# A change to a kernel

A Trainium2 kernel in Tile. Each change is traced through the code before it is run; then its result is given, and at the end why.

## The inputs

From the reference program:

~~~python
D_MODEL = 1024
BATCH = 1
SEQ = 1024
DEPTH = 1
DEC_BATCH = 8
DEC_SEQ = 8
PAST_LEN = 8192
PAGE_SIZE = 128
H_A = 4
DK_A = 64
DV_A = 128
GATE_RANK = 16
GATE_TAU = 16.0
GLA_CHUNK = 64
H_B = 4
Q_LORA = 384
KV_LORA = 256
QK_NOPE = 128
QK_ROPE = 64
V_B = 128
ROPE_BASE = 10000.0
Q_BLOCK = 128
MIX_WIDTH = H_A * DV_A + H_B * V_B
D_FF = 2816
CONV_W = 3
EPS = 1e-6
COLS = (H_A * DK_A, H_A * DK_A, H_A * DV_A, H_A * DV_A, GATE_RANK, Q_LORA, KV_LORA, QK_ROPE)
IN_COLS = sum(COLS)
kernel_name = "hymba_gla_mla_convffn_step"
~~~

The reference program's inputs, by name, type and shape:

~~~text
x_prompt: float32 [1, 1024, 1024]
x_sample: float32 [8, 8, 1024]
c_prompt: float32 [1, 1024]
c_sample: float32 [8, 1024]
cache_latent: float32 [1, 640, 128, 256]
cache_krope: float32 [1, 640, 128, 64]
state_gla: float32 [1, 8, 4, 64, 128]
state_conv: float32 [1, 8, 2, 5632]
page_table: int32 [8, 64]
w_ada: float32 [1, 1024, 6144]
b_ada: float32 [1, 6144]
g_pre_mix: float32 [1, 1024]
g_post_mix: float32 [1, 1024]
g_pre_ffn: float32 [1, 1024]
g_post_ffn: float32 [1, 1024]
w_in: float32 [1, 1024, 2256]
w_gla_a2: float32 [1, 16, 256]
b_gla_a: float32 [1, 256]
g_gla_out: float32 [1, 128]
g_mla_q: float32 [1, 384]
g_mla_kv: float32 [1, 256]
w_mla_uq: float32 [1, 384, 768]
w_mla_uk: float32 [1, 256, 4, 128]
w_mla_uv: float32 [1, 256, 4, 128]
g_mla_out: float32 [1, 128]
w_o: float32 [1, 1024, 1024]
w_ffn_up: float32 [1, 1024, 5632]
w_ffn_conv: float32 [1, 3, 5632]
b_ffn_conv: float32 [1, 5632]
w_ffn_down: float32 [1, 2816, 1024]
~~~

## The kernel

This version passes the check below. Parts that the changes do not touch are left out, as marked.

~~~python
from contextlib import ExitStack, contextmanager
from itertools import chain
import numpy as np
import concourse.bass as bass
import concourse.tile as tile
from concourse import mybir
from concourse.masks import make_identity
F32 = mybir.dt.float32
F32R = mybir.dt.float32r
I32 = mybir.dt.int32
U8 = mybir.dt.uint8
AF = mybir.ActivationFunctionType
ALU = mybir.AluOpType
AX = mybir.AxisListType
PSUM = bass.MemoryType.PSUM
DRAM = bass.MemoryType.DRAM
P = 128
D = 1024
# ... lines 19 to 21 left out
T = TP + NS
NTILE = 9
FF = 2816
NCH = FF // P
# ... lines 26 to 29 left out
LAT, RO = 256, 64
KEYS = 1024
GROUPS = ((0, 384), (384, 384), (768, 320))
# ... lines 33 to 82 left out
class Rows:
    def __init__(self, pool, name):
        self.hi = [pool.tile([P, 8, n], F32R, name=f"{name}h{g}") for g, (_, n) in enumerate(GROUPS)]
        self.lo = [pool.tile([P, 8, n], F32R, name=f"{name}l{g}") for g, (_, n) in enumerate(GROUPS)]
    def tile(self, i):
        o = slice(i % 3 * P, i % 3 * P + (64 if i == 8 else P))
        return self.hi[i // 3][:, :, o], self.lo[i // 3][:, :, o]
class Kernel:
# ... lines 91 to 94 left out
    def pool(self, name, bufs=1, **kw):
# ... lines 96 to 99 left out
    def lo(self, out, x, hi, eng=None):
        eng = eng or self.nc.gpsimd
        eng.tensor_tensor(out, x, hi.bitcast(F32), ALU.subtract)
    def split(self, pool, src, shape, tag, eng=None, bufs=None, hi_eng=None, n=None):
        kw = {} if bufs is None else dict(bufs=bufs)
        hi = pool.tile([P] + list(shape), F32R, name=tag + "h", tag=tag + "h", **kw)
        lo = pool.tile([P] + list(shape), F32R, name=tag + "l", tag=tag + "l", **kw)
        if n is not None:
            hi, lo = hi[:, :, 0:n], lo[:, :, 0:n]
        m = src.shape[0]
        h, l = hi[0:m], lo[0:m]
        if hi_eng is None:
            self.nc.scalar.copy(h, src)
        else:
            hi_eng.tensor_copy(h, src)
        self.lo(l, src, h, eng)
        return hi, lo
# ... lines 117 to 126 left out
    def halves(self, pool, ps, tag="rt", bufs=2):
        o = pool.tile([P, T if tag == "big" else D], F32, name=tag, tag=tag, bufs=bufs)[0:64, 0:ps.shape[1]]
# ... lines 129 to 131 left out
    def rstd(self, pool, ms, n, tag="rstd", ms2=None, full=False):
        p = ms.shape[0]
# ... lines 134 to 148 left out
        self.one = cp.tile([1, 1], F32, name="one")
# ... lines 150 to 161 left out
        nc.sync.dma_start(va[16:19], A["g_mla_q"].rearrange("o (c p) -> (o c) p", p=P))
        nc.sync.dma_start(va[20:64], w[0])
        nc.sync.dma_start(va[64:108], w[1])
        nc.sync.dma_start(vb[0:44], w[2])
        nc.sync.dma_start(vb[44:88], A["b_ffn_conv"].rearrange("o (c p) -> (o c) p", p=P))
        self.vt = cp.tile([P, 2, P], F32, name="vt")
        ps = pp.tile([P, 4, P], F32, name="tps", tag="T", bufs=2)[:, 0:2]
        nc.tensor.transpose(ps[:, 0, :], va, self.ident)
        nc.tensor.transpose(ps[:, 1, :], vb, self.ident)
        nc.vector.tensor_copy(self.vt, ps)
        self.g_pre = self.vt[:, 0, 0:8]
        self.g_ffn = self.vt[:, 0, 8:16]
        self.g_q = self.vt[:, 0, 16:19]
        self.cw0 = self.vt[:, 0, 20:64]
        self.cw1 = self.vt[:, 0, 64:108]
        self.cw2 = self.vt[:, 1, 0:44]
        self.cb = self.vt[:, 1, 44:88]
    def ada_start(self, cp):
        nc, A = self.nc, self.A
        with self.pool("adac") as vp, self.pool("adacp", space=PSUM) as pp:
            c9 = vp.tile([9, D], F32, name="c9")
            nc.sync.dma_start(c9[0:1], A["c_prompt"])
            nc.sync.dma_start(c9[1:9], A["c_sample"])
            s9 = vp.tile([9, D], F32, name="s9")
            nc.scalar.activation(s9, c9, AF.Silu)
            ps = pp.tile([P, 8, 9], F32, name="ps")
            for k in range(8):
                nc.tensor.transpose(ps[:, k, :], s9[:, k * P:(k + 1) * P], self.ident[0:9, 0:9])
            self.cT = cp.tile([P, 8, 32], F32, name="cT")
            nc.gpsimd.memset(self.cT, 0.0)
            nc.scalar.copy(self.cT[:, :, 0:9], ps)
        self.modT = {}
        self.modv = cp.tile([P, 4, 8, 9], F32, name="modv")
    def ada_rows(self, sec, mp, M=None):
        M = M if M is not None else mp.tile([P, D], F32, name="M", tag="M", bufs=1)
        self.nc.sync.dma_start(M[105:106], self.A["b_ada"][:, sec * D:(sec + 1) * D])
        return M
    def ada_section(self, sec, wp, pp, bufs, evac, rp=None):
        nc, A = self.nc, self.A
        w = A["w_ada"][0].rearrange("(a p) n -> p a n", p=P)
        rb = bufs[0]
        for half in range(2):
            ps = pp.tile([P, 512], F32, name="adaps", tag="A")
            for k2 in range(4):
                c0 = sec * D + half * 512
                raw = (rp or wp).tile([P, 2, 512], F32, name="wraw", tag="wraw", bufs=rb)
                nc.sync.dma_start(raw, w[:, 2 * k2:2 * k2 + 2, c0:c0 + 512])
                for kk in range(2):
                    k = 2 * k2 + kk
                    r = slice(32 * (k % 4), 32 * (k % 4) + 32)
                    nc.tensor.matmul(ps[r], self.cT[:, k, :], raw[:, kk, :], start=(k < 4), stop=(k > 3))
                yield 0.5
            evac(ps, half)
    def ada_mod(self, sec, slot, wp, pp, bufs, rp=None, M=None):
        M = M if M is not None else self.ada_rows(sec, wp)
        def evac(ps, half):
            self.nc.vector.tensor_copy(M[0:105, half * 512:(half + 1) * 512], ps[0:105])
            self.mod_T(M, pp, slot, half)
        return self.ada_section(sec, wp, pp, bufs, evac, rp)
    def ada_gate(self, k, wp, pp, mp, bufs):
        nc = self.nc
        sec = (2, 5)[k]
        M = mp.tile([P, D], F32, name="M", tag="M", bufs=1)[0:9]
        nc.sync.dma_start(M, self.A["b_ada"][:, sec * D:(sec + 1) * D].broadcast_to([9, D]))
        def evac(ps, half):
            o = slice(half * 512, (half + 1) * 512)
            for g in range(4):
                t = mp.tile([9, 512], F32, name="gpart", tag="gpart", bufs=2)
                nc.vector.tensor_copy(t, ps[32 * g:32 * g + 9])
                nc.vector.tensor_tensor(M[:, o], M[:, o], t, ALU.add)
            if half:
                nc.sync.dma_start(self.s_gate[k, 0:1], M[0:1])
                for t in range(8):
                    nc.sync.dma_start(self.s_gate[k, 1:].rearrange("(b t) d -> b t d", t=8)[:, t], M[1:9])
        return self.ada_section(sec, wp, pp, bufs, evac)
    def load_w(self, wp, src, eng, name="w", bufs=None, rp=None):
        rb, hb = bufs or (4, 6)
        raw = (rp or wp).tile([P, 2, 512], F32, name=name + "raw", tag=name + "raw", bufs=rb)
        hi = wp.tile([P, 2, 512], F32R, name=name + "hi", tag=name + "hi", bufs=hb)
        lo = wp.tile([P, 2, 512], F32R, name=name + "lo", tag=name + "lo", bufs=hb)
        n = src.shape[2]
        r, h, l = raw[:, :, 0:n], hi[:, :, 0:n], lo[:, :, 0:n]
        self.nc.sync.dma_start(r, src)
        self.nc.scalar.copy(h, r)
        self.lo(l, r, h, eng)
        return hi, lo
    def mod_T(self, M, pp, slot, half):
        nc = self.nc
        ps = pp.tile([P, 4, 9], F32, name="modps", tag="A")
        for k in range(4):
            c = 4 * half + k
            nc.tensor.matmul(ps[:, k, :], M[0:106, c * P:(c + 1) * P], self.sel, start=True, stop=True)
        nc.vector.tensor_copy(self.modv[:, slot, 4 * half:4 * half + 4], ps)
    def mod_scale(self, slot, g):
        nc = self.nc
# ... lines 257 to 259 left out
    def gate(self, k, gvec, gp, name, gb):
        nc = self.nc
        out = gp.tile([P, 2, D], F32, name=name)
        nc.sync.dma_start(gb, gvec.broadcast_to([P, D]))
        nc.sync.dma_start(out[:, 0], self.s_gate[k, 0:1].broadcast_to([P, D]))
# ... lines 265 to 275 left out
    def to_T(self, xp, pp, xn, h, i, slot, nraw=3, eng=None, both=None):
# ... lines 277 to 279 left out
        for q in range(2):
# ... lines 281 to 284 left out
            raw = xp.tile([P, 512], F32, name="hraw", tag="hraw", bufs=nraw)[:, 0:4 * n].rearrange("p (k t) -> p k t", k=4)
# ... lines 286 to 291 left out
            nc.vector.tensor_tensor(v4(raw), v4(ps), bc(self.modv[:, slot + 1]), ALU.mult)
            (eng or nc.gpsimd).tensor_tensor(v4(raw), v4(raw), bc(self.modv[:, slot]), ALU.add)
            if both is not None:
                nc.scalar.copy(both[:, ks, 0:64], raw)
                self.lo(both[:, ks, 64:], raw, both[:, ks, 0:64], nc.vector)
            nc.scalar.copy(hh[:, ks], raw)
            self.lo(hl[:, ks], raw, hh[:, ks], nc.vector)
    def phase1(self):
# ... lines 300 to 302 left out
        with ExitStack() as es:
# ... lines 304 to 306 left out
            def load(i):
                n = 64 if i == 8 else P
                loaded[i] = xt = xp.tile([P, T], F32, name="xt", tag="big", bufs=6)[:, 0:D]
                src = A["x_sample"].rearrange("b t d -> (b t) d") if i == 8 else A["x_prompt"][0, i * P:(i + 1) * P]
                nc.sync.dma_start(xt[0:n], src)
            def rows(i):
                n = 64 if i == 8 else P
                xt = loaded.pop(i)
                return self.norm_rows(xp, xt, n, xp.tile([P, T], F32, name="xn", tag="big", bufs=6)[:, 0:D])
            wp = es.enter_context(self.pool("w1", side="right"))
            grT = wp.tile([17, T], F32, name="grT")
            nc.vector.memset(grT, 1.0)
            w2 = wp.tile([17, 256], F32, name="w2")
            with self.pool("w0") as w0:
                Ms = [self.ada_rows(1, None, w0.tile([P, D], F32, name="M")),
                      self.ada_rows(0, None, zp.tile([P, NTILE, 2, RO], F32, name="M", tag="ropet").rearrange("p i a r -> p (i a r)")[:, 0:D])]
                def start(slot):
                    return self.ada_mod(slot, slot, wp, pp, (16, 6), w0, Ms.pop(0))
# ... lines 325 to 338 left out
            def group(c0, c1):
                return [self.load_w(wp, win[:, 2 * j:2 * j + 2, c0:c1], nc.vector if j % 2 else nc.gpsimd) for j in range(4)]
# ... lines 341 to 354 left out
            order = [8] + list(range(8))
# ... lines 356 to 373 left out
            def ada():
                yield from gates()
                for sec, slot in ((3, 2), (4, 3)):
                    yield from self.ada_mod(sec, slot, wp, pp, (4, 6))
                self.mod_scale(3, self.g_ffn)
                for k in range(2):
                    yield from self.ada_gate(k, wp, pp, wp, (4, 6))
            ada = ada()
            self.to_T(xp, pp, x8, h, 8, 0, eng=nc.vector, both=h8)
# ... lines 383 to 392 left out
            for i in order:
# ... lines 394 to 402 left out
                nc.scalar.copy(cqn[0:m, 384:400], ps[0:m, 0:16])
# ... lines 404 to 407 left out
                nc.scalar.copy(self.cqT[:, :, o], pt[:, 0:3, 0:m])
# ... lines 409 to 415 left out
            for i in order:
# ... lines 417 to 428 left out
                nc.scalar.copy(kv[:, LAT + RO:], kv[:, LAT:LAT + RO])
# ... lines 430 to 437 left out
            for c in range(4):
                st = xp.tile([P, T], F32, name="qkst", tag="big", bufs=6)
                for g, (c0, n) in enumerate(GROUPS):
# ... lines 441 to 444 left out
                    for k in range(8):
                        wh, wl = (w[k // 2][j][:, k % 2, c * P:(c + 1) * P] for j in range(2))
                        self.mm3(ps[:, 0:n], wh, wl, h.hi[g][:, k], h.lo[g][:, k], k == 0, k == 7)
                    if c < 2:
                        nc.scalar.mul(st[:, c0:c0 + n], ps[:, 0:n], 0.125)
                    else:
                        nc.scalar.copy(st[:, c0:c0 + n], ps[:, 0:n])
# ... lines 452 to 463 left out
            for c0, dst in ((512, self.s_v), (1024, self.s_r)):
                w = wnext
                for i in order:
# ... lines 467 to 480 left out
    def rope(self, xp, out, x, tab, h):
        nc = self.nc
        n = x.shape[0]
# ... lines 484 to 487 left out
        half = RO // 2
        nc.vector.tensor_tensor(t1[0:n], x, c, ALU.mult)
        nc.vector.tensor_tensor(t2[0:n, :, 0:half], x[:, :, half:], s[:, :, 0:half].broadcast_to([n, h, half]), ALU.mult)
        nc.vector.tensor_tensor(t2[0:n, :, half:], x[:, :, 0:half], s[:, :, half:].broadcast_to([n, h, half]), ALU.mult)
        nc.vector.tensor_tensor(out, t1[0:n], t2[0:n], ALU.add)
    def gla(self):
        nc, A = self.nc, self.A
        with ExitStack() as es:
# ... lines 496 to 516 left out
            order = (4, 0, 1, 2, 3)
            with self.pool("glas") as sp:
                ahead = self.gla_load(bp, 4)
                for n, g in enumerate(order):
                    X, ahead = ahead, self.gla_load(bp, order[n + 1]) if n < 4 else None
# ... lines 522 to 529 left out
            for n in (2, 3, 4):
                inter = self.gla_inter(G, bp, None, pm, X)
                X, ahead = ahead, self.gla_load(bp, order[n + 1]) if n < 4 else None
# ... lines 533 to 562 left out
    def gla_intra(self, G, bp, pm, X):
# ... lines 564 to 576 left out
        nc.scalar.copy(bT, bps)
# ... lines 578 to 581 left out
        for li, L in enumerate(LEVELS):
# ... lines 583 to 593 left out
            else:
# ... lines 595 to 604 left out
                k2 = kT.rearrange("p a (x s) -> p (a x) s", s=2 * L)
                q2 = qT.rearrange("p a (x s) -> p (a x) s", s=2 * L)
                nc.vector.tensor_tensor(a2[:, :, 0:L], k2[:, :, 0:L], e2[:, 0], ALU.mult)
# ... lines 608 to 623 left out
            src = lps.rearrange("p (x t) -> p x t", t=w)
            if L:
                ao = ao.rearrange("p x (y s) -> p x y s", s=2 * L)[:, :, :, L:2 * L]
                src = src.rearrange("p x (y s) -> p x y s", s=L)
# ... lines 628 to 630 left out
            nc.vector.copy_predicated(ao, msk, src)
# ... lines 632 to 650 left out
        nc.scalar.copy(ke, kps)
        yield 1.0
    def gla_inter(self, G, bp, sp, pm, X):
# ... lines 654 to 658 left out
        if not sample:
            S, Sb = G.S, G.Sb
            at2 = att.rearrange("p (a i) t -> p a i t", a=2)
            for c in range(nch):
# ... lines 663 to 678 left out
                if par:
                    nc.scalar.copy(o_sb[:, i], ops)
# ... lines 681 to 686 left out
                for h in range(2):
                    hr = slice(64 * h, 64 * h + 64)
                    nc.scalar.copy(Sb[hr, :, h], S[hr])
# ... lines 690 to 698 left out
        nc.sync.dma_start(self.s_mix[t0:t0 + n, 0:512].rearrange("(i p) d -> p i d", p=m), o_sb)
# ... lines 700 to 711 left out
    def gla_sample(self, cp, pm, qe, ke, dec, v, at2, o_sb):
# ... lines 713 to 720 left out
        def load(b):
            Ss.append(cp.tile([P, 2, P], F32, name="Sall", tag="Sall", bufs=5))
# ... lines 723 to 728 left out
        for b in range(8):
# ... lines 730 to 734 left out
            for h in range(2):
                hr = slice(64 * h, 64 * h + 64)
                nc.scalar.copy(Sb[hr, :, h], Ss[b][hr])
# ... lines 738 to 752 left out
        nc.scalar.copy(o_sb[0:64, 0], ops[64:P])
# ... lines 754 to 759 left out
    def mla_loads(self, xp):
        nc, A = self.nc, self.A
        raw = lambda n: xp.tile([P, T], F32, name="wm", tag="big", bufs=6)[:, 0:n]
        self.uqraw = [raw(768) for _ in range(3)]
        for k in range(3):
            nc.sync.dma_start(self.uqraw[k], A["w_mla_uq"][0, k * P:(k + 1) * P])
        self.ukraw = raw(1024).rearrange("p (a n) -> p a n", a=2)
        nc.sync.dma_start(self.ukraw, A["w_mla_uk"][0].rearrange("(a p) h n -> p a (h n)", p=P))
    def mla_weights(self, mp, pp):
        nc, A = self.nc, self.A
        self.uq = mp.tile([P, 3, 768], F32R, name="uqh"), mp.tile([P, 3, 768], F32R, name="uql")
        for k in range(3):
            raw = self.uqraw[k]
            nc.vector.tensor_scalar(raw, raw, self.g_q[:, k:k + 1], None, ALU.mult)
        for o in (slice(0, 192), slice(192, 768)):
            for k in range(3):
                nc.scalar.copy(self.uq[0][:, k, o], self.uqraw[k][:, o])
                self.lo(self.uq[1][:, k, o], self.uqraw[k][:, o], self.uq[0][:, k, o], nc.vector)
            yield
        self.uk = mp.tile([P, 4, 256], F32R, name="ukh"), mp.tile([P, 4, 256], F32R, name="ukl")
        for h2 in range(2):
            ps = pp.tile([P, 2, 2, P], F32, name="qps", tag="Q")
# ... lines 782 to 787 left out
            nc.scalar.copy(self.uk[0][:, o], p3)
            self.lo(self.uk[1][:, o], p3, self.uk[0][:, o], nc.vector)
    def split_cq(self, c0, n, eng=None):
        return self.split(self.qp, self.cqT[:, :, c0:c0 + n], (3, 320), "cqs", eng, bufs=2, n=n)
    def queries(self, qp, pp, c0, n, rope, ql=None, cqs=None):
        nc = self.nc
        W = 320
        o = slice(c0, c0 + n)
        m = n if ql is None else n - 64
        uqh, uql = self.uq
        cqh, cql = cqs or self.split_cq(c0, n)
        psum = lambda: pp.tile([P, 512], F32, name="qps", tag="Q")
# ... lines 800 to 802 left out
        for h in range(4):
# ... lines 804 to 808 left out
            if ql is not None:
                nc.scalar.copy(qs[0][:, h], ps[:, m:])
                self.lo(qs[1][:, h], ps[:, m:], qs[0][:, h], nc.vector)
# ... lines 812 to 819 left out
                yield 1.3
        qr = qp.tile([P, 2, W], F32, name="qr", tag="qr", bufs=1)[:, :, 0:n]
        wr = [w.rearrange("p k (h x) -> p k h x", h=4)[:, :, :, P:] for w in self.uq]
        for i in range((n + P - 1) // P):
            m = min(n - i * P, P)
            oo = slice(i * P, i * P + m)
            ps = pp.tile([P, 4, RO], F32, name="qps", tag="Q")[0:m]
            mm = nc.tensor.matmul
            for k in range(3):
                mm(ps, cqh[:, k, oo], wr[0][:, k], start=(k == 0), stop=False)
                mm(ps, cqh[:, k, oo], wr[1][:, k], start=False, stop=False)
                mm(ps, cql[:, k, oo], wr[0][:, k], start=False, stop=(k == 2))
            rr = qp.tile([P, 4, RO], F32, name="rr", tag="rr", bufs=1)[0:m]
            self.rope(qp, rr, ps, rope[0:m, i], 4)
            pt = pp.tile([P, 2, P], F32, name="qps", tag="Q")[:, :, 0:m]
            for p in range(2):
                nc.tensor.transpose(pt[:, p], rr[:, 2 * p:2 * p + 2].rearrange("p h r -> p (h r)"), self.ident[0:m, 0:m])
            nc.scalar.mul(qr[:, :, oo], pt, SCALE)
            yield 1.2
        return qn, qr
    def store_queries(self, qn, qr, c0, n):
        nc = self.nc
        o = slice(c0, c0 + n)
        nc.sync.dma_start(self.s_qn[:, :, o].rearrange("c p t -> p c t"), qn[:, :, 0:n])
        nc.sync.dma_start(self.s_qr[:, :, o].rearrange("c p t -> p c t"), qr[:, :, 0:n])
    def sample_queries(self, zs, xs, ds, es2):
        nc, A = self.nc, self.A
        mp = zs.enter_context(self.pool("mla"))
        self.pq = pq = zs.enter_context(self.pool("mqp", bufs=4, space=PSUM))
        weights = self.mla_weights(mp, pq)
        next(weights)
        self.qp = qp = zs.enter_context(self.pool("mq"))
        cqs = self.split_cq(832, T - 832, nc.vector)
        for _ in weights:
            pass
        xs.close()
        vp = ds.enter_context(self.pool("dv", side="right"))
        self.kp = kp = ds.enter_context(self.pool("dk", side="right"))
        self.nq = zs.enter_context(self.pool("nq"))
        with ExitStack() as es:
            wq = es2.enter_context(self.pool("dw", side="right"))
            self.lp = es2.enter_context(self.pool("dl", side="right"))
            self.Qd = wq.tile([P, 4, 8, 4, 8], F32, name="Qd")
            nc.vector.memset(self.Qd[:, 2:4], 0.0)
            dq = es.enter_context(self.pool("dq", side="right"))
            self.uv = vp.tile([P, 2, 512], F32, name="uv")
            nc.sync.dma_start(self.uv, A["w_mla_uv"][0].rearrange("(a p) h n -> p a (h n)", p=P))
            self.gmo = vp.tile([P, P], F32, name="gmo")
            nc.sync.dma_start(self.gmo, A["g_mla_out"].broadcast_to([P, P]))
            c0 = 832
            r2 = dq.tile([P, 2, 2, RO], F32, name="rope2")
            nc.sync.dma_start(r2, A["c_rope"][c0:T].rearrange("(i p) a r -> p i a r", p=P))
            self.qs = qs = self.nq.tile([P, 2, 4, 64], F32, name="qs")
            qn, qr = self.run_all(self.queries(qp, pq, c0, T - c0, r2, qs, cqs))
            self.store_queries(qn, qr, c0, TP - c0)
            self.qrs = qrs = self.nq.tile([P, 2, 64], F32, name="qrs")
            nc.vector.tensor_copy(qrs, qr[:, :, TP - c0:])
            Qd = self.Qd
            for a in range(2):
                nc.vector.tensor_copy(Qd[:, a].rearrange("p b h t -> p h b t"), qs[:, a].rearrange("p h (b t) -> p h b t", t=8))
            for d in range(2):
                for hh in range(2):
                    nc.vector.tensor_copy(Qd[64 * d:64 * d + 64, 2 + d].rearrange("p b (a h) t -> p h a b t", h=2)[:, hh],
                                          qrs[64 * hh:64 * hh + 64].rearrange("p a (b t) -> p a b t", t=8))
    def run_all(self, gen):
        while True:
            try:
                next(gen)
            except StopIteration as e:
                return e.value
    def prompt_keys(self, kp, bp, pq):
        nc = self.nc
        self.kTh = kp.tile([P, 3, TP], F32R, name="kTh")
        self.kTl = kp.tile([P, 3, TP], F32R, name="kTl")
        for i in range(8):
            kv = bp.tile([P, 3, P], F32, name="kvl", tag="kvl", bufs=2)
            o = slice(i * P, (i + 1) * P)
            nc.sync.dma_start(kv.rearrange("p c k -> p (c k)"), self.s_kv[o])
            ps = pq.tile([P, 3, P], F32, name="qps", tag="Q")
            for c in range(3):
                nc.tensor.transpose(ps[:, c], kv[:, c], self.ident)
            nc.scalar.copy(self.kTh[:, :, o], ps)
            self.lo(self.kTl[:, :, o], ps, self.kTh[:, :, o], nc.vector)
            yield
    def prompt_queries(self, keys):
        new = chain(self.mla_new(self.kp, self.nq, self.pq, self.qs, self.qrs), keys)
        for c0, n in ((0, 256), (256, 256), (512, 320)):
            gen = self.queries(self.qp, self.pq, c0, n, self.ropet[:, c0 // P:])
            while True:
                try:
                    yield next(gen)
                except StopIteration as e:
                    self.store_queries(*e.value, c0, n)
# ... lines 913 to 927 left out
    def mla_prompt(self):
        nc, A = self.nc, self.A
        with ExitStack() as es:
# ... lines 931 to 940 left out
            nc.scalar.copy(causal, craw)
            def split2(x, name):
                n = x.shape[2]
                t = bp.tile([P, TP], F32R, name=name, tag="pp", bufs=4)[:, 0:4 * n].rearrange("p (j a n) -> p j a n", j=2, a=2)
                nc.scalar.copy(t[:, 0], x)
                self.lo(t[:, 1], x, t[:, 0], nc.vector)
                return t
            def keys(h):
                raw = bp.tile([P, 2, P], F32, name="ukr", tag="ukr")
                nc.sync.dma_start(raw, A["w_mla_uk"][0, :, h].rearrange("(a p) n -> p a n", p=P))
                uk = split2(raw, "uks")
                K = [kp.tile([P, TP], F32R, name=x, tag=x) for x in ("Kh", "Kl")]
                for s0 in (0, 512):
# ... lines 954 to 957 left out
                    nc.scalar.copy(K[0][:, so], ps)
                    self.lo(K[1][:, so], ps, K[0][:, so], nc.vector)
                    yield 1.3
                self.K = K
            def vals(pr):
                uv = split2(self.uv[:, :, 256 * pr:256 * pr + 256], "uvs")
                V = [mv.tile([P, 8, 256], F32R, name=x, tag=x) for x in ("vh", "vl")]
                for j0 in range(0, 8, 2):
# ... lines 966 to 971 left out
                    nc.scalar.copy(V[0][:, x], ps)
                    self.lo(V[1][:, x], ps, V[0][:, x], nc.vector)
                    yield 1.3
                self.V = V
            def scores(h, m):
# ... lines 977 to 982 left out
                qh, ql = self.split(bp, q, (256,), "qls", eng=nc.vector)
                qrs = bp.tile([P, 256], F32R, name="qrs", tag="qrs", bufs=1)
                nc.gpsimd.tensor_copy(qrs, qr)
                self.lo(qrs[64:P], qr[64:P], qrs[64:P], nc.vector)
                Kh, Kl = self.K
                ps_, ls = [], ep.tile([P, 2], F32, name="ls", tag="ls", bufs=4)
                for i in range(2):
# ... lines 990 to 1019 left out
                    ps_.append(p)
                self.pend.append((h, m, ps_, ls))
            def values(h, m, ps_, ls):
# ... lines 1023 to 1025 left out
                for j0 in range(0, end, 2):
                    part = [(j, i) for j in (j0, j0 + 1) for i in range(2) if (j, i) != (end, 0)]
                    n = len(part)
                    pt = pq.tile([P, 4, P], F32, name="pt", tag="Q", bufs=1)[:, 0:n]
# ... lines 1030 to 1033 left out
                    nc.scalar.copy(pth, pt)
                    self.lo(ptl, pt, pth, nc.vector)
# ... lines 1036 to 1040 left out
                nc.scalar.copy(ol, ops.rearrange("p (i t) -> p i t", i=2))
                ri = ep.tile([P, 2], F32, name="ri", tag="ri", bufs=2)
                nc.vector.reciprocal(ri, ls)
                ob = pq.tile([P, 2, P], F32, name="pt", tag="Q", bufs=1)
# ... lines 1045 to 1050 left out
                nc.sync.dma_start(self.s_mix[256 * m:256 * m + 256, 512 + h * P:640 + h * P].rearrange("(i p) v -> p i v", p=P), o2)
# ... lines 1052 to 1063 left out
    def mla_sample(self, es):
        nc, A = self.nc, self.A
        idx = self.idx
        bp = es.enter_context(self.pool("db", bufs=2, side="right"))
        psK = es.enter_context(self.pool("dpk", bufs=2, space=PSUM, side="right"))
        psS = es.enter_context(self.pool("dps", bufs=1, space=PSUM, side="right"))
        psV = es.enter_context(self.pool("dpv", bufs=1, space=PSUM, side="right"))
        cl = A["cache_latent"][0].rearrange("n (s j) l -> (n s) (j l)", j=8)
        ck = A["cache_krope"][0].rearrange("n (s j) l -> (n s) (j l)", j=8)
        self.ML = ML = self.kp.tile([32, 2, 8], F32, name="ML")
        self.od = od = self.kp.tile([P, 2, 4, 8, 8], F32, name="od")
        for b in range(8):
            Q = self.Qd[:, :, b].rearrange("p c h t -> p c (h t)")
            mrun = nmo = lrun = oacc = mnext = None
            for pc in range(NPAGE * PAGE // KEYS // 2):
                S = psS.tile([P, 512], F32, name="S", tag="S")
                Ls = []
                for half in range(2):
                    col = b * 8 + 2 * pc + half
                    L = self.lp.tile([P, 8, LAT], F32, name="L", tag="L", bufs=5)
                    R = self.lp.tile([P, 8, RO], F32, name="R", tag="R", bufs=3)
                    Ls.append(L)
                    io = bass.IndirectOffsetOnAxis(ap=idx[:, col:col + 1], axis=0)
                    nc.gpsimd.indirect_dma_start(L.rearrange("p j l -> p (j l)"), None, cl, io)
                    nc.gpsimd.indirect_dma_start(R.rearrange("p j l -> p (j l)"), None, ck, io)
                    if half == 0:
                        KT = bp.tile([P, 2, 16, P], F32, name="KT", tag="KT", bufs=1)
                        KR = bp.tile([P, 8, P], F32, name="KR", tag="KR", bufs=1)
                    for q in range(5):
                        ps = psK.tile([P, 4, P], F32, name="kps", tag="K")
                        for k in range(4):
                            x = L[:, 4 * (q % 2) + k, q // 2 * P:q // 2 * P + P] if q < 4 else R[:, 2 * k:2 * k + 2].rearrange("p j r -> p (j r)")
                            nc.tensor.transpose(ps[:, k], x, self.ident)
                        j0 = 8 * half + q % 2 * 4
                        nc.scalar.copy(KT[:, q // 2, j0:j0 + 4] if q < 4 else KR[:, 4 * half:4 * half + 4], ps)
                        yield 0.5
                S2 = S.rearrange("p (j two k) -> p two j k", two=2, k=32)
                for c in range(4):
                    for g in range(4):
                        r = slice(32 * g, 32 * g + 32)
                        if c < 2:
                            nc.tensor.matmul(S[r], Q[:, c], KT[:, c, :, r], start=(c == 0), stop=False)
                        else:
                            nc.tensor.matmul(S2[r, c - 2], Q[:, c], KR[:, :, r], start=False, stop=(c == 3))
                yield 4.4
                rm = bp.tile([P, 1], F32, name="rm", tag="rm")
                nc.vector.tensor_reduce(rm, S, AX.X, ALU.max)
                mg = mnext or bp.tile([32, 5], F32, name="mg", tag="mg", bufs=3)
                for g in range(4):
                    nc.vector.tensor_copy(mg[:, g:g + 1], rm[32 * g:32 * g + 32])
                first = pc == 0
                mnext = bp.tile([32, 5], F32, name="mg", tag="mg", bufs=3)
                mnew = mnext[:, 4:5]
                nc.vector.tensor_reduce(mnew, mg[:, 0:4 if first else 5], AX.X, ALU.max)
                nm = bp.tile([P, 1], F32, name="nm", tag="nm", bufs=3)
                for g in range(4):
                    nc.vector.tensor_scalar(nm[32 * g:32 * g + 32], mnew, -1.0, None, ALU.mult)
                p = bp.tile([P, 512], F32, name="p", tag="p", bufs=1)
                rs = bp.tile([P, 1], F32, name="rs", tag="rs")
                nc.scalar.activation(p, S, AF.Exp, bias=nm, accum_out=rs)
                if mrun is not None:
                    al = bp.tile([P, 1], F32, name="al", tag="al")
                    nc.scalar.activation(al, nmo, AF.Exp, scale=-1.0, bias=nm)
                    ln = bp.tile([P, 1], F32, name="ln", tag="ln", bufs=3)
                    nc.vector.scalar_tensor_tensor(ln, lrun, al, rs, ALU.mult, ALU.add)
                    lrun = ln
                else:
                    lrun = rs
                mrun, nmo = mnew, nm
                pt = bp.tile([P, 512], F32, name="pt", tag="pt")
                nc.vector.transpose(pt, p)
                O = psV.tile([P, LAT], F32, name="O", tag="O")
                for j in range(16):
                    r = slice(32 * (j % 4), 32 * (j % 4) + 32)
                    nc.tensor.matmul(O[r], pt[:, 32 * j:32 * j + 32], Ls[j // 8][:, j % 8], start=(j < 4), stop=(j > 11))
                on = bp.tile([P, LAT], F32, name="on", tag="on")
                if oacc is None:
                    nc.vector.tensor_copy(on, O)
                else:
                    nc.vector.scalar_tensor_tensor(on, oacc, al, O, ALU.mult, ALU.add)
                oacc = on
                yield 4.0
            fps = psV.tile([P, 2, 32], F32, name="fps", tag="O")
            for a in range(2):
                nc.tensor.matmul(fps[:, a], oacc[:, a * P:(a + 1) * P], self.small[:, SELG], start=True, stop=True)
            nc.scalar.copy(od[:, :, :, b], fps.rearrange("p a (h t) -> p a h t", t=8))
            lps = psV.tile([32, 1], F32, name="lps", tag="O")
            nc.tensor.matmul(lps, self.small[:, SELG], lrun, start=True, stop=True)
            nc.scalar.copy(ML[:, 1, b:b + 1], lps)
            nc.scalar.copy(ML[:, 0, b:b + 1], mrun)
    def mla_merge(self, psV):
# ... lines 1155 to 1157 left out
        with ExitStack() as es:
# ... lines 1159 to 1192 left out
            nc.sync.dma_start(self.s_mix[TP:T, 512:1024], o[:, 0])
# ... lines 1194 to 1197 left out
    def mla_new(self, kp, qp, pq, ql, qr):
        nc = self.nc
        kv = qp.tile([64, LAT + 2 * RO], F32, name="kvn")
        nc.sync.dma_start(kv, self.s_kv[TP:T])
        ps = pq.tile([P, 3, 64], F32, name="qps", tag="Q")
        for c in range(3):
            nc.tensor.transpose(ps[:, c], kv[:, c * P:(c + 1) * P], self.ident[0:64, 0:64])
        kT = qp.tile([P, 4, 64], F32, name="kTn", tag="kTn")[:, 0:3]
        nc.vector.tensor_copy(kT, ps)
        yield
        s = qp.tile([64, 4, 64], F32, name="sn")
        s2 = s.rearrange("p (a b) k -> p b a k", b=2)
        for par in range(2):
            sps = pq.tile([64, 2, 64], F32, name="qps", tag="Q")
            hr = slice(64 * par, 64 * par + 64)
            for hh in range(2):
                h = 2 * hh + par
                for a in range(2):
                    nc.tensor.matmul(sps[:, hh], ql[:, a, h], kT[:, a], start=(a == 0), stop=False)
                nc.tensor.matmul(sps[:, hh], qr[hr, hh], kT[hr, 2], start=False, stop=True)
            nc.vector.tensor_tensor(s2[:, par], sps, self.small[0:64, SMASK].rearrange("p (o k) -> p o k", o=1).broadcast_to([64, 2, 64]), ALU.add)
        yield
        m1 = kp.tile([64, 4], F32, name="m1")
        nc.vector.tensor_reduce(m1, s, AX.X, ALU.max)
        nc.vector.tensor_tensor(s, s, m1.rearrange("p (h o) -> p h o", o=1).broadcast_to([64, 4, 64]), ALU.subtract)
        nc.scalar.activation(s, s, AF.Exp)
        l1 = kp.tile([64, 4], F32, name="l1")
        nc.vector.tensor_reduce(l1, s, AX.X, ALU.add)
        yield
        pt = pq.tile([64, 4, 64], F32, name="qps", tag="Q")
        for h in range(4):
            nc.tensor.transpose(pt[:, h], s[:, h], self.ident[0:64, 0:64])
        pT = qp.tile([P, 4, 64], F32, name="pTn", tag="kTn")[0:64]
        nc.vector.tensor_copy(pT, pt)
        yield
        ops = pq.tile([P, 2, 4, 64], F32, name="qps", tag="Q")
        for a in range(2):
            nc.tensor.matmul(ops[:, a].rearrange("p h n -> p (h n)"), kv[:, a * P:(a + 1) * P], pT.rearrange("p h n -> p (h n)"), start=True, stop=True)
        ol = qp.tile([P, 2, 4, 64], F32, name="o1l")
        nc.scalar.copy(ol, ops)
        yield
        ups = pq.tile([64, 4, P], F32, name="qps", tag="Q")
        self.uv_mm(ups, ol)
        o1 = kp.tile([64, 4, P], F32, name="o1")
        nc.vector.tensor_copy(o1, ups)
        self.new = o1, m1, l1
    def block(self, src, eng, wp=None):
        shape = [P, src.shape[1], src.shape[2]]
        raw = self.wp[0].tile(shape, F32, name="uraw", tag="uraw", bufs=2)
        self.nc.sync.dma_start(raw, src)
        if wp is None:
            hi, lo = self.pair(shape)
        else:
            hi, lo = (wp.tile(shape, F32R, name=x, tag=x, bufs=2) for x in ("uhi", "ulo"))
        self.nc.scalar.copy(hi, raw)
        self.lo(lo, raw, hi, eng)
        return hi, lo
    def pair(self, shape, k=None):
        if k is None:
            k = self.nblock % 4
            self.nblock += 1
        return [self.wp[k > 0].tile(shape, F32R, name=x, tag=f"{x}{k}", bufs=1) for x in ("uhi", "ulo")]
    def out_weights(self):
        nc, A = self.nc, self.A
        wo = A["w_o"][0].rearrange("(a p) n -> p a n", p=P)
        self.wo = [self.block(wo[:, :, 256 * q:256 * q + 256], nc.vector) for q in range(4)]
    def out_proj(self, es, ds):
        nc, A = self.nc, self.A
        with ExitStack() as ob:
            bp = ob.enter_context(self.pool("ob", bufs=2))
            pt_ = self.pt
            order = [0, 1, 2, 3, 4, 5, 8, 6, 7]
            sizes = lambda i: (slice(i * P, min(i * P + P, T)), min(P, T - i * P))
            def prepare(i):
                o, n = sizes(i)
                mx = bp.tile([P, D], F32, name="mx", tag="mx")
                nc.sync.dma_start(mx[0:n], self.s_mix[o])
                m = bp.tile([P, 8, P], F32R, name="mh", tag="mh")
                mh = m[:, :, 0:n]
                ml = m[:, :, n:] if i == 8 else bp.tile([P, 8, P], F32R, name="ml", tag="ml")
                for q in range(2):
                    ps = pt_.tile([P, 4, P], F32, name="tps", tag="T")[:, :, 0:n]
                    for k in range(4):
                        nc.tensor.transpose(ps[:, k], mx[0:n, (4 * q + k) * P:(4 * q + k + 1) * P], self.ident[0:n, 0:n])
                    ks = slice(4 * q, 4 * q + 4)
                    nc.scalar.copy(mh[:, ks], ps)
                    self.lo(ml[:, ks], ps, mh[:, ks], nc.vector)
                return m, ml
            def project(i, mh, ml):
                o, n = sizes(i)
                xt = bp.tile([P, D], F32, name="xt", tag="xt")
                src = A["x_sample"].rearrange("b t d -> (b t) d") if i == 8 else A["x_prompt"][0, o]
                nc.sync.dma_start(xt[0:n], src)
                y = self.pu.tile([P, D], F32, name="y", tag="Y", bufs=2)
                for q in range(4):
                    wh, wl = self.wo[q]
                    yq = y[:, 256 * q:256 * q + 256]
                    if i == 8:
                        self.mm2(yq, mh, [(wh[:, k], wl[:, k]) for k in range(8)], q % 2 == 0, q % 2 == 1)
                        continue
                    for k in range(8):
                        self.mm3(yq, mh[:, k], ml[:, k], wh[:, k], wl[:, k], k == 0 and q % 2 == 0, k == 7 and q % 2 == 1)
                if i == 8:
                    y = self.halves(bp, y)
                self.residual(bp, y[0:n], xt[0:n], gate[0:n, 1 if i == 8 else 0])
                nc.sync.dma_start(self.s_x2[o], xt[0:n])
                return self.norm_rows(bp, xt, n, bp.tile([P, D], F32, name="rt", tag="rt"))
            turn = lambda i, xn: self.to_T(bp, pt_, xn, hT, i, 2, 2, nc.vector)
            mixes = [prepare(order[0]), prepare(order[1])]
            gate = self.gate(0, A["g_post_mix"], self.gt, "gt1", bp.tile([P, D], F32, name="rt", tag="rt"))
            last = None
            for j, i in enumerate(order):
                xn = project(i, *mixes.pop(0))
                if j == 0:
                    self.mla_merge(pt_)
                    ds.close()
                    hT = Rows(es.enter_context(self.pool("h2", side="right")), "g")
                if j + 2 < NTILE:
                    mixes.append(prepare(order[j + 2]))
                if last is not None:
# ... lines 1318 to 1321 left out
    def residual(self, bp, y, xt, gate):
        nc = self.nc
        n = y.shape[0]
        ms = bp.tile([P, 1], F32, name="ms", tag="ms")
        t = bp.tile([P, D], F32, name="rt", tag="rt")
# ... lines 1327 to 1330 left out
    def up_blocks(self, c2, engs):
        up = self.A["w_ffn_up"][0].rearrange("(a p) n -> p a n", p=P)
        return [self.block(up[:, :, ag * FF + c2 * 256:ag * FF + c2 * 256 + 256], engs[ag]) for ag in range(2)]
    def up_mm(self, ps, w, cc, hT, g):
        for k in range(8):
            c = slice(cc * P, (cc + 1) * P)
            self.mm3(ps, w[0][:, k, c], w[1][:, k, c], hT.hi[g][:, k], hT.lo[g][:, k], k == 0, k == 7)
# ... lines 1338 to 1356 left out
    def ffn_up(self, hT):
        nc, A = self.nc, self.A
        NS2 = 2
        with ExitStack() as es:
# ... lines 1361 to 1366 left out
            for q in range(11):
                raw = bp.tile([18, 512], F32, name="scraw", tag="st")[0:16]
                nc.sync.dma_start(raw, sc[:, q * 512:(q + 1) * 512])
                ps = px.tile([P, 4, 16], F32, name="scps", tag="T")
                for k in range(4):
                    nc.tensor.transpose(ps[:, k], raw[:, k * P:(k + 1) * P], self.ident[0:16, 0:16])
# ... lines 1373 to 1377 left out
            for c2 in range(NCH // 2):
                ws = self.up0 if c2 == 0 else self.up_blocks(c2, [nc.vector, nc.vector] if c2 == 1 else [nc.gpsimd, nc.gpsimd])
                for cc in range(2):
                    c = 2 * c2 + cc
                    res = []
                    for ag in range(2):
# ... lines 1384 to 1388 left out
                        for g, (c0, n) in enumerate(GROUPS):
# ... lines 1390 to 1394 left out
                            m = min(n, TP - c0)
                            last = c == NCH - 1 and g == 2
                            copy = nc.vector.tensor_copy if last else nc.scalar.copy
                            copy(u[:, 2 + c0:2 + c0 + m], ps[:, 0:m])
                            if m < n:
                                copy(us[:, :, 2:10], ps[:, m:n].rearrange("p (b t) -> p b t", t=8))
                        copy = nc.vector.tensor_copy if last else nc.gpsimd.tensor_copy
                        copy(nT[:, ch, 0:2], u[:, TP:TP + 2])
                        copy(nT[:, ch, 2:18].rearrange("p (b t) -> p b t", t=2), us[:, :, 8:10])
# ... lines 1404 to 1410 left out
                        res.append(y)
# ... lines 1412 to 1418 left out
                for ag in range(2):
                    c0 = ag * NCH + 2 * c2 + 2 - m
                    ps = px.tile([18, 4, P], F32, name="ncps", tag="T")[:, 0:m]
                    for k in range(m):
                        nc.tensor.transpose(ps[:, k], nT[:, c0 + k], self.ident)
                    st = bp.tile([18, 512], F32, name="ncst", tag="st")[:, 0:m * P]
                    nc.vector.tensor_copy(st, ps.rearrange("p k n -> p (k n)"))
                    o = slice(c0 * P, (c0 + m) * P)
                    nc.sync.dma_start(A["o_conv_p"][0, 0, :, o], st[0:2])
                    nc.sync.dma_start(A["o_conv_s"][0].rearrange("b j n -> (b j) n")[:, o], st[2:18])
    def ffn_down(self):
        nc, A = self.nc, self.A
        with ExitStack() as es:
            cp = es.enter_context(self.pool("gc"))
            wp = es.enter_context(self.pool("gw", bufs=2))
# ... lines 1434 to 1438 left out
            def load(i, kk, first=False):
                n = 64 if i == 8 else P
                o = slice(i * P, i * P + n)
                if first:
                    raw = self.wp[0].tile([P, 16, P], F32, name="graw", tag="uraw", bufs=2)
                    g, gl = self.pair([P, 16, P], (self.nblock + 1) % 4)
                    raw, g, gl = raw[:, 0:11], g[:, 0:11], gl[:, 0:11]
                else:
                    raw = bp.tile([P, 11, P], F32, name="graw", tag="graw")[:, :, 0:n]
                    g = bp.tile([P, 11, P], F32R, name="gh", tag="gh")
                    gl = g[:, :, n:] if i == 8 else bp.tile([P, 11, P], F32R, name="gl", tag="gl")
                nc.sync.dma_start(raw, self.s_g[11 * kk:11 * kk + 11, :, o].rearrange("c p t -> p c t"))
                nc.scalar.copy(g[:, :, 0:n], raw)
                self.lo(gl, raw, g[:, :, 0:n], nc.vector)
                rows[i, kk] = g, gl
            load(0, 0, True)
            for h in range(2):
# ... lines 1456 to 1458 left out
                for j in range(6):
                    if j < 4:
                        self.nblock = n0 + (0, 2, 3, 1)[j]
                    hi, lo = self.block(down[:, 4 * j:min(4 * j + 4, NCH), c], nc.vector if j % 2 else nc.gpsimd, wp if j > 3 else None)
                    ws += [(hi[:, k], lo[:, k]) for k in range(hi.shape[1])]
                pss = {}
                for i, kk in [(i, kk) for t in ((0, 1, 2), (3,), (4,), (5,), (6,), (8, 7)) for kk in range(2) for i in t]:
                    n = 64 if i == 8 else P
                    o = slice(i * P, i * P + n)
                    if kk == 0:
                        pss[i] = py.tile([P, 512], F32, name="yps", tag="Y")
                    ps = pss[i]
                    if (i, kk) not in rows:
                        load(i, kk)
                    g, gl = rows.pop((i, kk))
                    if h == 1 and kk == 1:
                        xt = bp.tile([P, D], F32, name="xt", tag="xt")
                        nc.sync.dma_start(xt[0:n], self.s_x2[o])
                        gt = gate[0:n, 1 if i == 8 else 0]
                        t = bp.tile([P, D], F32, name="rt", tag="rt")
# ... lines 1479 to 1482 left out
                    if i == 8:
                        self.mm2(ps, g, ws[11 * kk:11 * kk + 11], kk == 0, kk == 1)
                    for k in range(11 if i < 8 else 0):
                        wh, wl = ws[11 * kk + k]
                        self.mm3(ps, g[:, k], gl[:, k], wh, wl, kk == 0 and k == 0, kk == 1 and k == 10)
                    if kk == 0:
# ... lines 1489 to 1491 left out
                    if h == 0:
                        nc.scalar.copy(y0[0:n, i], ps[0:n])
                        if i == 2:
                            gate = self.gate(1, A["g_post_ffn"], cp, "gt2", cp.tile([P, D], F32, name="gt2g"))
                    else:
# ... lines 1497 to 1500 left out
                        for c0, c1 in ((0, 512), (512, D)):
                            nc.vector.scalar_tensor_tensor(t[0:n, c0:c1], t[0:n, c0:c1], rs, xt[0:n, c0:c1], ALU.mult, ALU.add)
                            nc.sync.dma_start(dst[:, c0:c1], t[0:n, c0:c1])
# ... lines 1504 to 1515 left out
    def run(self, stop=None):
        nc = self.nc
        with ExitStack() as es:
# ... lines 1519 to 1526 left out
            self.s_mix = dp.tile([T, D], F32, name="s_mix")
            self.s_x2 = dp.tile([T, D], F32, name="s_x2")
            self.s_gate = dp.tile([2, 65, D], F32, name="s_gate")
# ... lines 1530 to 1537 left out
            with ExitStack() as zs, ExitStack() as xs:
# ... lines 1539 to 1543 left out
                with ExitStack() as es2:
# ... lines 1545 to 1548 left out
                    def main():
# ... lines 1550 to 1553 left out
                        self.wp = [fs.enter_context(self.pool(f"fw{j}")) for j in range(2)]
# ... lines 1555 to 1561 left out
            with ExitStack() as hs:
                with self.pool("pt", bufs=2, space=PSUM) as self.pt, self.pool("pu", space=PSUM) as self.pu:
                    hT = self.out_proj(hs, ds)
                    gs.close()
                    if stop == "wo":
# ... lines 1567 to 1575 left out
_OUTS = [('o_y_p', (1, TP, D)), ('o_y_s', (BS, TS, D)), ('o_lat_p', (1, 1, TP, LAT)), ('o_kr_p', (1, 1, TP, RO)),
         ('o_gla_p', (1, 1, 4, 64, P)), ('o_conv_p', (1, 1, 2, 2 * FF)), ('o_lat_s', (1, BS, TS, LAT)),
         ('o_kr_s', (1, BS, TS, RO)), ('o_gla_s', (1, BS, 4, 64, P)), ('o_conv_s', (1, BS, 2, 2 * FF))]
def build(inputs, stop=None):
# ... lines 1580 to 1585 left out
    for name, a in arrays.items():
        A[name] = nc.dram_tensor(name, a.shape, mybir.dt.from_np(a.dtype), kind="ExternalInput").ap()
    for name, shape in _OUTS:
        A[name] = nc.dram_tensor(name, shape, F32, kind="ExternalOutput").ap()
# ... lines 1590 to 1597 left out
~~~

## The check

Each version is built for the chip and then run in the instruction-level simulator with its race detector on. The run must end, and the outputs must be finite and agree with the reference within bounds. A version can fail by a data race, a semaphore race, a deadlock, NaN or inf, wrong values, a read of memory that it has not written, or a refusal by the build. The simulator fills memory that was never written with NaN and refuses most reads of bytes that still belong to an earlier tile. Tile gives a tile its slot at its first write; tiles of one tag take their slots in the order in which the code first writes them, while other ready work may be reordered; a deadlock over slots is found when the kernel is built.

## Change 1, to the kernel above

~~~diff
--- before.py
+++ after.py
@@ -860,7 +860,6 @@
             wq = es2.enter_context(self.pool("dw", side="right"))
             self.lp = es2.enter_context(self.pool("dl", side="right"))
             self.Qd = wq.tile([P, 4, 8, 4, 8], F32, name="Qd")
-            nc.vector.memset(self.Qd[:, 2:4], 0.0)
             dq = es.enter_context(self.pool("dq", side="right"))
             self.uv = vp.tile([P, 2, 512], F32, name="uv")
             nc.sync.dma_start(self.uv, A["w_mla_uv"][0].rearrange("(a p) h n -> p a (h n)", p=P))
@@ -1104,7 +1103,8 @@
                         if c < 2:
                             nc.tensor.matmul(S[r], Q[:, c], KT[:, c, :, r], start=(c == 0), stop=False)
                         else:
-                            nc.tensor.matmul(S2[r, c - 2], Q[:, c], KR[:, :, r], start=False, stop=(c == 3))
+                            d = slice(64 * (c - 2), 64 * (c - 2) + 64)
+                            nc.tensor.matmul(S2[r, c - 2], Q[d, c], KR[d, :, r], start=False, stop=(c == 3))
                 yield 4.4
                 rm = bp.tile([P, 1], F32, name="rm", tag="rm")
                 nc.vector.tensor_reduce(rm, S, AX.X, ALU.max)
~~~

### Trace

1. Hunk one removes `nc.vector.memset(self.Qd[:, 2:4], 0.0)`, the only whole-range write of `Qd[:, 2:4]` (SBUF, pool "dw", [P, 4, 8, 4, 8] F32). Hunk two changes the rope matmul for c = 2, 3: stationary `Q[d, c]` and moving `KR[d, :, r]` with `d` = 0:64 for c = 2 and 64:128 for c = 3. The output `S2[r, c - 2]`, its flags, the PSUM tag "S" and all slots stay.

2. Which bytes of `Qd[:, 2:4]` are still written? `nc.vector.tensor_copy(Qd[64 * d:64 * d + 64, 2 + d]...[:, hh], qrs[64 * hh:64 * hh + 64]...)`. With d = 0, partitions 0-63 of chunk 2; with d = 1, partitions 64-127 of chunk 3. The view "p b (a h) t -> p h a b t" with h=2, indexed by hh, covers heads hh, 2+hh; hh = 0, 1 covers all four heads, all 8 b, all 8 t. Each half-chunk is therefore full. Unwritten now: partitions 64-127 of chunk 2, and 0-63 of chunk 3.

3. Which bytes are read? `Q = self.Qd[:, :, b].rearrange("p c h t -> p c (h t)")` gives [P, 4, 32]. c = 0, 1 read all partitions, written by `Qd[:, a]` copies. c = 2 reads `Q[0:64, 2]`, c = 3 reads `Q[64:128, 3]`. These coincide with the written halves of step 2. No other printed line reads `Qd`; the remaining consumers of sample attention use `qs` and `qrs` through `mla_new`. The unwritten halves are not touched.

4. Is the arithmetic the same? Before, chunk 2 contracted 128 rows with rows 64-127 zero. KR comes from transposing `R[:, 2 * k:2 * k + 2]` with "p j r -> p (j r)", so rows 0-63 hold the even key of the pair and 64-127 the odd key. `S2` is "p (j two k) -> p two j k", so index c-2 = 0 is even keys and 1 odd. Rows 0-63 with two=0 and rows 64-127 with two=1 match. Dropped products were zeros.

5. Shapes: lhsT `Q[d, c]` is [64, 32]; rhs `KR[d, :, r]` is [64, 8, 32], 256 columns; out `S2[r, c-2]` is [32, 8, 32]. Both operands start at partition 0 or both at 64, and the output at 32g. The Trainium skill's tensor engine page takes the row position from the operand start partition (0/32/64/96) and the column position from the output. K = 64 at start 64 is legal; `mla_new` also uses `qr[hr, hh]` with `kT[hr, 2]` for hr = 64:128.

6. Could two row tiles now collide in one PSUM bank? For c = 2, output quadrant g, rows 0-63; then c = 3, same quadrant, rows 64-127. The loop order is c outer, g inner: (2,0),(2,1),(2,2),(2,3),(3,0),(3,1)... The PSUM page says two TensorE writes from different row tiles of one tiling mode into one bank × quadrant raise the collision error. Row tiles 0-63 and 64-127 are disjoint, so the matmuls may run concurrently. S is one bank ([P, 512] F32 = 2 KiB). Tile gives TensorE pairs queue order only, with row tiles named as the exception. Before, every matmul spanned all 128 rows, so none were different row tiles.

7. Is this closed by anything? (2,3) is directly followed by (3,0): same bank, different column tiles, different row tiles. (2,0) and (3,0) share a quadrant, with three matmuls between of the same row tile, each 256 columns. No semaphore or other-row matmul separates them. In `mla_new`, each `sps` tile uses one hr, but full-row matmuls precede: `ql[:, a, h]` at K = 128, then hr rows; that occupies overlapping rows, and par = 0 and 1 have separate PSUM tiles. So that kernel deliberately splits parity per tile. The same care is missing here.

8. Accumulation flags: `start=(c == 0)` clears bits per quadrant for c = 0 covering all 512 columns; c = 2, 3 accumulate on 256 strided columns each, whose bits are set. Values would be right absent the collision.

9. Removed waits: the memset's ordering before the Qd copies goes, and with hunk two's half reads nothing else depends on it; the copies still precede the matmuls through tracked writes. Space is unchanged.

10. Weighing: reads, values and shapes close. The remaining fault is matmuls on rows 0-63 and 64-127 writing the same S bank with queue order alone, which a PSUM bank-conflict check would report on the first page pair. Forecast: a data race, with a pass possible if such pairs are treated as ordered.

Verdict before the run: it fails with a data race (chance of passing: 36 in 100).

### Result

The version failed with a data race.

~~~text
PsumBankConflict: PSUM bank conflict (core 0): PE WRITE(S_2783) and the earlier PE WRITE(S_2783) both use PSUM bank 5, partitions 0-31, and nothing orders them: the earlier instruction is PE instruction #1662 and engine PE is only synchronized with PE instructions through #1635. PSUM collision: two Tensor Engine matmuls from different row tiles (stationary operands at SBUF partitions 0 and 64, tiling mode 64x32) write the same PSUM bank quadrant (partitions 0-31 and 0-31) without ordering. The PE array runs different row tiles of one tiling mode concurrently; on trn2 this is NRT error 1004 (PSUM_COLLISION) at 4 or more fp32 columns per matmul and silently wrong sums at 1-2 columns.
Prior Instruction I-2933 :  PE Matmult out=[dt.float32@S_2783_set:[[512, 32], [64, 8], [1, 32]]] in=[dt.float32@KR_2793_set:[[1024, 64], [128, 8], [1, 32]], dt.float32@Qd_2615_set+512:[[1024, 64], [1, 32]]] start_tensor_calc=False stop_tensor_calc=False tile_size=(64, 32) tile_position=(0, 0) 
Current Instruction I-2937 :  PE Matmult out=[dt.float32@S_2783_set+32:[[512, 32], [64, 8], [1, 32]]] in=[dt.float32@KR_2793_set+65536:[[1024, 64], [128, 8], [1, 32]], dt.float32@Qd_2615_set+66304:[[1024, 64], [1, 32]]] start_tensor_calc=False stop_tensor_calc=True tile_size=(64, 32) tile_position=(64, 0) 
~~~

## Trying a fix

Steps 6 and 7 found this. I-2933 is pair (2,0), stationary at partition 0; I-2937 is (3,0), at partition 64; both write bank 5, partitions 0-31. This repair is to make c = 3 wait for c = 2; a VectorE read of S between them does, without another PSUM bank.

~~~diff
--- before.py
+++ after.py
@@ -1098,5 +1098,8 @@
                         yield 0.5
                 S2 = S.rearrange("p (j two k) -> p two j k", two=2, k=32)
+                rm = bp.tile([P, 1], F32, name="rm", tag="rm")
                 for c in range(4):
+                    if c == 3:
+                        nc.vector.tensor_reduce(rm, S[:, 31:33], AX.X, ALU.max)
                     for g in range(4):
                         r = slice(32 * g, 32 * g + 32)
@@ -1107,5 +1110,4 @@
                             nc.tensor.matmul(S2[r, c - 2], Q[d, c], KR[d, :, r], start=False, stop=(c == 3))
                 yield 4.4
-                rm = bp.tile([P, 1], F32, name="rm", tag="rm")
                 nc.vector.tensor_reduce(rm, S, AX.X, ALU.max)
                 mg = mnext or bp.tile([32, 5], F32, name="mg", tag="mg", bufs=3)
~~~

Column 31 is written by c = 2 in all four quadrants and column 32 by c = 3, so the read waits for the former and holds back the latter. Both columns are already written by c = 0. The final reduction overwrites rm, and no slot or byte is added. The remaining risk is a read inside the open accumulation group, before stop; the hardware allows it when synchronised, and the written bits stay as they are. Chance of passing: 86 in 100.

The patched version stopped with an error in the simulator.

~~~text
RuntimeError: Attempt to read from psum tensor S_2783 but that data is in the middle of an accumulation group. 
~~~

### A second try, on top of the first

The first try placed its order where the message's condition fails: columns 31:33 of S_2783 were read after c = 2, but stop comes only with c = 3, so the group was open. The patch fell short; the run ended on this refusal, so it does not show whether the wait cures the bank conflict. A repair has to supply a closed group at the read and no accumulation after its stop. Each key parity sums c = 0, c = 1 and its own rope chunk, so the parities can be two complete groups over disjoint columns: even with c = 0, 1, 2, then the read of the finished column 31, then odd with c = 0, 1, 3. The odd start clears bits only, not the even data; mla_new fills both hh parts of sps so.

~~~diff
--- before.py
+++ after.py
@@ -1099,14 +1099,16 @@
                 S2 = S.rearrange("p (j two k) -> p two j k", two=2, k=32)
                 rm = bp.tile([P, 1], F32, name="rm", tag="rm")
-                for c in range(4):
-                    if c == 3:
-                        nc.vector.tensor_reduce(rm, S[:, 31:33], AX.X, ALU.max)
-                    for g in range(4):
-                        r = slice(32 * g, 32 * g + 32)
-                        if c < 2:
-                            nc.tensor.matmul(S[r], Q[:, c], KT[:, c, :, r], start=(c == 0), stop=False)
-                        else:
-                            d = slice(64 * (c - 2), 64 * (c - 2) + 64)
-                            nc.tensor.matmul(S2[r, c - 2], Q[d, c], KR[d, :, r], start=False, stop=(c == 3))
+                K2 = KT.rearrange("p c (j two) k -> p c two j k", two=2)
+                for two in range(2):
+                    d = slice(64 * two, 64 * two + 64)
+                    for c in (0, 1, 2 + two):
+                        for g in range(4):
+                            r = slice(32 * g, 32 * g + 32)
+                            if c < 2:
+                                nc.tensor.matmul(S2[r, two], Q[:, c], K2[:, c, two, :, r], start=(c == 0), stop=False)
+                            else:
+                                nc.tensor.matmul(S2[r, two], Q[d, c], KR[d, :, r], start=False, stop=True)
+                    if two == 0:
+                        nc.vector.tensor_copy(rm, S[:, 31:32])
                 yield 4.4
                 nc.vector.tensor_reduce(rm, S, AX.X, ALU.max)
~~~

Every column of S now gets its own stop, and column 31 is complete when VectorE reads it. The odd group shares no bytes with that read, so its wait rests on Tile keeping two engines on one bank of a tensor apart. That wait also puts the rows 0-63 matmuls before the rows 64-127 ones. Each column keeps its sum and order; eight matmuls per S tile are added and no space. The bank-level wait is the main risk. Chance of passing: 84 in 100.

The patched version passed the check.

The pass shows that the conflict is gone once the rows 0-63 matmuls are ordered before the rows 64-127 ones; the patched version was not run on a chip. The regrouping also puts the odd group's eight full-row matmuls between the two row tiles, and the run does not separate their effect from that of the VectorE wait. The patch cures the fault and keeps both hunks' aim. It gives up overlap: the odd group's c = 0 and c = 1 also wait for VectorE, and the copied `rm` value is overwritten unused. "A repair has to supply a closed group at the read" holds only for a repair that reads S between the row tiles in this simulator; an own PSUM tile for each row tile would need no such read. "No accumulation after its stop" is unproven: no run tried that, and on the chip `last_mm` behaves as 0x0.

## Why change 1 failed

The rule is on the Trainium skill's PSUM page: two TensorE writes from different row tiles of one tiling mode may not reach one bank quadrant at once, and the software has to order them. The message shows that their place in the queue does not count as that order. Disjoint columns do not help. Before the change each of these matmuls contracted all 128 rows, so no two were different row tiles.

The first try met a second rule, one of the simulator: a read of PSUM inside an open accumulation group is refused. The page allows a synchronised read there on hardware, so this refusal is no fault that a chip would meet.

A chip is exposed to the first fault: the PSUM page measured error 1004 for such pairs at 4 or more columns, and each rope matmul here writes 256. This kernel itself was not run on one.

The trace in hindsight. Step 6 decided it, with step 7's order and its count of three matmuls between (2,0) and (3,0).

The first result settles step 10's doubt, "a pass possible if such pairs are treated as ordered": they are not. Step 10's "first page pair" is likely; the offsets show b = 0, and nothing printed names `pc`. Step 7's (2,3) against (3,0) is in two quadrants and is not reported.

Steps 2 to 5, on unwritten halves, arithmetic and shapes, are borne out by the patched version: it runs without the `memset`, with the same half-row operands, and its values agree. Step 8's flags were replaced by one group per key parity, so that run does not test them.

To carry over. When a full-row matmul is cut into contractions starting at different partitions, check whether matmuls of different row tiles of one tiling mode write the same PSUM bank quadrant, even in disjoint columns: TensorE queue order alone does not separate them. If a PSUM read by another engine is to supply the order, let it read data whose accumulation group is closed: this simulator refused the read here of data in the middle of a group; the hardware allows a synchronised read inside an open group.
